# A change to a kernel

A Trainium2 kernel in raw Bass. Each change is traced through the code before it is run; then its result is given, and at the end why.

## The inputs

From the reference program:

~~~python
D_MODEL = 1024
BATCH = 1
SEQ = 256
DEPTH = 2
CTX_LEN = 256
GRID_W = 64
NORM_EPS = 1e-6
N_BRANCHES = 3
GLA_HEADS = 4
GLA_DK = D_MODEL // (2 * GLA_HEADS)
GLA_DV = D_MODEL // GLA_HEADS
GLA_QK = GLA_HEADS * GLA_DK
GLA_V = GLA_HEADS * GLA_DV
GLA_RANK = 16
GLA_TEMP = 16.0
GLA_CHUNK = 64
HEAD_DIM = 128
ATT_Q_HEADS = D_MODEL // HEAD_DIM
ATT_KV_HEADS = ATT_Q_HEADS // 4
ATT_GROUP = ATT_Q_HEADS // ATT_KV_HEADS
ATT_Q = ATT_Q_HEADS * HEAD_DIM
ATT_KV = ATT_KV_HEADS * HEAD_DIM
ROPE_THETA = 10000.0
Q_BLOCK = 128
LRU_WIDTH = D_MODEL
LRU_BLOCKS = 8
LRU_BW = LRU_WIDTH // LRU_BLOCKS
LRU_C = 8.0
LRU_CONV = 4
LRU_CONV_LEFT = 2
D_FF = 2816
FFN_CONV = 3
FFN_CONV_LEFT = 1
IN_SPLITS = (GLA_QK, GLA_QK, GLA_V, GLA_V, GLA_RANK, GLA_RANK,
             ATT_Q, ATT_KV, ATT_KV, LRU_WIDTH, LRU_WIDTH, N_BRANCHES * D_MODEL)
D_IN = 2 * GLA_QK + 2 * GLA_V + 2 * GLA_RANK + ATT_Q + 2 * ATT_KV + 2 * LRU_WIDTH + N_BRANCHES * D_MODEL
~~~

The reference program's inputs, by name, type and shape:

~~~text
x: float32 [1, 256, 1024]
c: float32 [1, 1024]
ctx: float32 [1, 256, 1024]
c_ctx: float32 [1024]
w_ada: float32 [2, 1024, 6144]
b_ada: float32 [2, 6144]
norm_gains: float32 [2, 4, 1024]
w_in: float32 [2, 1024, 9760]
gla_w_decay: float32 [2, 2, 16, 512]
gla_b_decay: float32 [2, 2, 512]
gla_norm_g: float32 [2, 1024]
att_q_norm_g: float32 [2, 128]
att_k_norm_g: float32 [2, 128]
lru_conv_w: float32 [2, 4, 1024]
lru_conv_b: float32 [2, 1024]
lru_w_gates: float32 [2, 2, 2, 8, 128, 128]
lru_b_gates: float32 [2, 2, 2, 1024]
lru_lambda: float32 [2, 2, 1024]
w_branch: float32 [2, 3, 1024, 1024]
w_out: float32 [2, 1024, 1024]
ffn_w_up: float32 [2, 1024, 5632]
ffn_conv_w: float32 [2, 3, 5632]
ffn_conv_b: float32 [2, 5632]
ffn_w_down: float32 [2, 2816, 1024]
~~~

## The kernel

This version passes the check below. Parts that the changes do not touch are left out, as marked.

~~~python
from contextlib import ExitStack
import numpy as np
import concourse.bass as bass
from concourse import mybir
F32 = mybir.dt.float32
F32R = mybir.dt.float32r
I32 = mybir.dt.int32
ALU = mybir.AluOpType
ACT = mybir.ActivationFunctionType
AX_X = mybir.AxisListType.X
P = 128
D_MODEL, SEQ, CTX, DEPTH, GRID_W = 1024, 256, 256, 2, 64
TOK = CTX + SEQ
KT = D_MODEL // P
# ... lines 15 to 20 left out
FT = D_FF // P
UK, UC = 4, 256
RAW, HI, LEAD = 7, 3, 2
# ... lines 24 to 29 left out
NPAR = _at
# ... lines 31 to 48 left out
UNIT, PAIR_UNIT, LAST_UNIT, PAIR_AT = [], {}, {}, {}
# ... lines 50 to 59 left out
for _u, (_, _, _, _, _q) in enumerate(UNIT):
# ... lines 61 to 69 left out
def ada_edges():
    lru, y, up, down = (first_unit(0, n) for n in ("g0", "y", "up", "down"))
# ... lines 72 to 77 left out
RING, RING_W, RING_A = [], {}, {}
# ... lines 79 to 86 left out
class Chain:
    def __init__(self, eng, sem):
        self.eng, self.sem, self.k = eng, sem, 0
    def link(self, ins):
        ins.then_inc(self.sem, 1)
        self.k += 1
        self.eng.wait_ge(self.sem, self.k)
def build(nc, xt, cvec, crow, weights, w_ada, w_ada_rows, w_gate, w_lr, w_dec, params, rope, out):
    with ExitStack() as ctx:
        def sb(name, shape, dt=F32):
            return ctx.enter_context(nc.sbuf_tensor(name, shape, dt))
        def sem(name):
            return ctx.enter_context(nc.semaphore(name))
        ident = sb("ident", [P, P])
        ones = sb("ones", [P, P])
        swap = sb("swap", [P, P])
        keep = sb("keep", [P, 2, P])
        par = sb("par", [P, DEPTH, NPAR])
        cin = sb("cin", [P, KT, 2])
        csil = sb("csil", [P, KT, 2])
        msum = sb("msum", [P, 4, 2])
        mod = sb("mod", [P, DEPTH, 6 * KT, 2])
# ... lines 109 to 115 stand in the diff
        mx = sb("mx", [P, 4, 2])
        nb = sb("nb", [P, 4, 2])
        sums = sb("sums", [P, 4, 2])
        rsum = sb("rsum", [P, 4, 2])
        SLOT = 4 * TOK
        base = -(-nc.sbuf_base // 64) * 64
        slots = (nc.sbuf_usable_end - base) // SLOT
        ctx.enter_context(nc.sbuf_tensor("arena", [P, slots * TOK], F32, align_bytes=64))
        def at(name, slot, shape, dt=F32, extra=0):
            size = 4 * int(np.prod(shape[1:]))
            assert slot * SLOT + extra + size <= slots * SLOT, (name, slot, size, slots)
            return nc.alloc_sbuf_tensor_at(name, shape, dt, offset=base + slot * SLOT + extra)
        def tiles(name, slot, n, dt=F32):
            return at(name, slot, [P, n, TOK], dt)
        X, H, WR, WH, M = 0, 8, 24, 24 + 2 * RAW, 24 + 2 * RAW + 2 * HI
        x = tiles("x", X, KT)
        hh, hl = tiles("hh", H, KT, F32R), tiles("hl", H + KT, KT, F32R)
        y2, sq = tiles("y2", H, KT), tiles("sq", H + KT, KT)
        wraw = [at(f"wraw{i}", WR + 2 * i, [P, UK, UC]) for i in range(RAW)]
        wlo = [at(f"wlo{i}", WR + 2 * i, [P, UK, UC], F32R) for i in range(RAW)]
# ... lines 136 to 144 left out
        nt0 = tiles("nt0", M + 36, KT)
# ... lines 146 to 155 left out
        keT = at("keT", M + 43, [P, 2, TOK // P, P])
        attm = tiles("attm", M + 45, 2)
        go = at("go", M + 47, [P, TOK // P, DV])
        lr = at("lr", M + 49, [P, TOK])
        atts = tiles("atts", M + 50, 1)
        prob = [tiles(f"prob{i}", M + 8 + 2 * i, 2) for i in range(2)]
        probT = [at(f"probT{i}", M + 12 + 2 * i, [P, TOK // P, SEQ]) for i in range(2)]
# ... lines 163 to 165 left out
        arot = [at(f"arot{i}", s_, [P, 2, SEQ]) for i, s_ in enumerate((M + 46, M + 49))]
# ... lines 167 to 169 left out
        l_tr = tiles("l_tr", M + 18, 2)
        l_ti, l_a, l_th = (tiles(n, M + 44 + 2 * i, 2) for i, n in enumerate(("l_ti", "l_a", "l_th")))
        wgate = at("wgate", M + 50, [P, 4, P])
        mh, ml = tiles("mh", M, KT, F32R), tiles("ml", M + 36, KT, F32R)
        SCRATCH = {"out": ((M + 20, M + 22, M + 24), (M + 26, M + 28, M + 30), (H + 8, H + 10, H + 12), M + 32, M + 33),
# ... lines 175 to 182 stand in the diff
        ps = ctx.enter_context(nc.psum_tensor("ps", [P, 8, 512], F32))
        PAIR = [ps[:, 0:2], ps[:, 2:4]]
        PAIR_OUT = [ps[:, 4:6], ps[:, 6:8]]
        KEEP = keep[:].bitcast(I32)
        MOD = [mod[:, l] for l in range(DEPTH)]
        s_in = [sem(f"x_loaded{j}") for j in range(4)]
        s_cin, s_par, s_rope = sem("cond_loaded"), sem("params_loaded"), sem("rope_loaded")
# ... lines 190 to 192 left out
        s_gate = sem("gate_weights_full")
        ada_full = [sem(f"ada_first_full{i}") for i in range(SUBS)]
        s_round, s_rowc = sem("ada_rounds_done"), sem("ada_rows_copied")
        s_red, s_ada = sem("ada_columns_done"), sem("ada_columns_taken")
        taken = [sem("pair0_taken"), sem("pair1_taken")]
# ... lines 198 to 204 stand in the diff
        s_nt, s_hhi, s_hf, s_h = sem("scaled_made"), sem("h_hi_made"), sem("h_full_made"), sem("h_made")
        s_x = sem("x_updated")
        s_sp, s_c4 = sem("softplus_parts_made"), sem("softplus_made")
        s_lrw, s_wdec = sem("lr_weights_loaded"), sem("decay_weights_loaded")
# ... lines 209 to 220 left out
        s_pn, s_pt, s_ptc, s_av = sem("probs_normed"), sem("probs_transposed"), sem("probsT_copied"), sem("att_out_done")
        s_ahi, s_alo = sem("att_hi"), sem("att_lo")
        s_lz, s_ltz, s_lt = sem("lru_logits_done"), sem("lru_logits_taken"), sem("lru_exps_made")
        s_lin, s_ls, s_lh = sem("lru_inputs_made"), sem("lru_sqrt_made"), sem("lru_h_made")
# ... lines 225 to 232 stand in the diff
            return par[:, l, a:b]
        def c0_of(l):
            return 0 if l < DEPTH - 1 else CTX
        def segs_of(c0):
# ... lines 237 to 251 left out
        HSCALE = HD ** -0.5
# ... lines 253 to 264 left out
        def _(sp_):
# ... lines 266 to 279 left out
            for k in range(0, KT, 2):
                sp_.wait_ge(s_x, KT * (2 * DEPTH - 1) + k + 2)
                sp_.dma_start(out[:, k:k + 2], x[:, k:k + 2, CTX:TOK]).then_inc(s_out, 16)
# ... lines 283 to 286 left out
        def _(pool):
            pool.dma_start(cin[:], cvec).then_inc(s_cin, 16)
            pool.dma_start(par[:], params).then_inc(s_par, 16)
            nc.gpsimd.memset(ident[:], 0.0).then_inc(s_const, 1)
# ... lines 291 to 293 left out
            def select(v, op, fill, base, pattern, mult):
                nonlocal made
                pool.wait_ge(s_const, made)
                nc.gpsimd.affine_select(out=v, in_=v, compare_op=op, fill=fill, base=base, pattern=pattern,
                                        channel_multiplier=mult).then_inc(s_const, 1)
# ... lines 299 to 337 left out
        def _(act):
            chain = Chain(act, s_c_act)
            link = chain.link
            A_ = nc.scalar.activation
            def hi(u):
# ... lines 343 to 345 left out
                A_(whi[u % HI][:], wraw[RING_W[u] % RAW][:], ACT.Copy).then_inc(s_hi, 1)
# ... lines 347 to 360 left out
            def branch(l, name, i, f):
                dst, norm = (mixed, 1) if name == "out" else (y2, 3)
                for s in segs_of(c0_of(l)):
                    c = slice(s * CTX, (s + 1) * CTX)
                    ins = A_(dst[:, 2 * i + f, c], PAIR[PAIR_AT[l, name, i] % 2][:, f, c], ACT.Copy,
                             scale=gmod[:, l, norm, 2 * i + f, s:s + 1])
                return ins
            def evac_first(q):
                l, name, i, _, _ = UNIT[PAIR_UNIT[q]]
                c0, pair_, done = c0_of(l), PAIR[q % 2], taken[q % 2]
# ... lines 371 to 373 left out
                if name == "gqk":
                    A_(gqk[:, i, 0, c0:], pair_[:, 0, c0:], ACT.Copy)
                    A_(gqk[:, i, 1, :], pair_[:, 1, :], ACT.Copy).then_inc(done, 1)
                elif name == "gv":
                    A_(gv[:, :, DV * i:DV * (i + 1)], pair_.rearrange("p a (b c) -> p (a b) c", c=256), ACT.Copy)\
                        .then_inc(done, 1)
                elif name == "akv" and i == 0:
                    A_(ak[:], pair_, ACT.Copy).then_inc(done, 1)
                elif name == "akv":
                    A_(av[:], pair_.rearrange("p a (b c) -> p (a b) c", c=256), ACT.Copy).then_inc(done, 1)
                elif name == "aq":
                    A_(aq[:, 2 * i:2 * i + 2, c0:], pair_[:, :, c0:], ACT.Copy).then_inc(done, 1)
                elif name == "lx":
                    for f in range(2):
                        t = 2 * i + f
                        ins = A_(xc[:, t], pair_[:, f], ACT.Identity, scale=pcol(l, "cw")[:, 2 * KT + t:2 * KT + t + 1],
                                 bias=pcol(l, "cb")[:, t:t + 1])
# ... lines 391 to 394 left out
                elif name == "y":
                    ev_free(l, name, i)
                    A_(ev[:, :, c0:], pair_[:, :, c0:], ACT.Gelu_apprx_tanh).then_inc(done, 1)
                elif name in ("g0", "g1", "g2"):
                    ev_free(l, name, i)
                    A_(ev[:, :, c0:], pair_[:, :, c0:], ACT.Tanh, scale=0.5).then_inc(done, 1)
                elif name in ("out", "down"):
                    m = 2 * l + (name == "down")
                    squares, scaled_squares, _ = sums_of[name][min(i, 1)]
                    act.wait_ge(s_gain, 4 * l + (1 if name == "out" else 3) + 1)
                    branch(l, name, i, 0)
                    branch(l, name, i, 1).then_inc(s_yt, 1)
                    if i == 2:
                        act.wait_ge(s_acc, 2 * m + 1)
                    A_(squares[:, :, c0:], pair_[:, :, c0:], ACT.Square).then_inc(done, 1)
# ... lines 410 to 412 left out
                elif name == "up":
# ... lines 414 to 416 left out
                    for f in range(2):
                        t = 2 * i + f
                        ins = A_(fa[j][:, f, c0:], pair_[:, f, c0:], ACT.Identity,
                                 scale=pcol(l, "fw")[:, t + 2 * FT:t + 2 * FT + 1], bias=pcol(l, "fb")[:, t:t + 1])
                    ins.then_inc(s_eva, 1)
            def evac_second(q):
                l, name, i, _, _ = UNIT[PAIR_UNIT[q]]
                c0, two = c0_of(l), slice(2 * i, 2 * i + 2)
                if name == "y":
                    act.wait_ge(s_prod, prod_count(l, "y", i))
                    A_(bh[:, two, c0:], xc[:, two, c0:], ACT.Copy).then_inc(s_evh, 1)
                elif name == "b2":
                    act.wait_ge(s_mix, mix_count(l, "b2", i))
                    A_(mh[:, two, c0:], mixed[:, two, c0:], ACT.Copy, scale=0.5).then_inc(s_evh, 1)
                elif name == "up":
# ... lines 432 to 435 left out
                    A_(fh[:, i, c0:], fa[j][:, 1, c0:], ACT.Copy).then_inc(s_evh, 1)
# ... lines 437 to 440 left out
                if u + LEAD < NU and u + LEAD not in LATE:
                    hi(u + LEAD)
                if q >= 0:
                    evac_second(q)
# ... lines 445 to 450 stand in the diff
                    act.wait_ge(s_gain, 4 * l + gain + 1) if n else act.wait_ge(s_c_gain, 1 + k // 2)
                    act.wait_ge(s_nt, KT * n + k + 1)
                    for dst, done in ((hh, s_hhi), (src, s_hf)):
                        for s in segs_of(c0):
                            c = slice(s * CTX, (s + 1) * CTX)
                            ins = A_(dst[:, k, c], src[:, k, c], ACT.Identity, scale=gmod[:, l, gain, k, s:s + 1],
                                     bias=MOD[l][:, 8 * shift + k, s:s + 1])
                        ins.then_inc(done, 1)
                    if k in ((2, 4) if n else (4, 5)):
                        hi(u0 + (1 + k // 2 if n else k - 2))
            def boundary(l, name):
                m, c0, q = 2 * l + (name == "down"), c0_of(l), PAIR_AT[l, name, 3]
                last, pair_ = m == 2 * DEPTH - 1, PAIR[q % 2]
                squares, scaled_squares, _ = sums_of[name][2]
                branches = (mixed if name == "out" else y2)[:, 6:8, c0:]
                if name == "down":
                    act.wait_ge(s_acc, 2 * m + 2)
                act.wait_ge(s_half, m + 1)
                A_(squares[:, 0, c0:], pair_[:, 0, c0:], ACT.Square).then_inc(s_tsq, 1)
                branch(l, name, 3, 0).then_inc(s_yt, 1)
                if not last:
                    act.wait_ge(s_yt, 4 * m + 4)
                    A_(scaled_squares[:, 0, c0:], branches[:, 0], ACT.Square).then_inc(s_tsq, 1)
                    hi(LATE[m])
                wait_pair_used(act, q)
                A_(squares[:, 1, c0:], pair_[:, 1, c0:], ACT.Square).then_inc(s_sq, 1)
                branch(l, name, 3, 1).then_inc(taken[q % 2], 1)
# ... lines 478 to 488 stand in the diff
                load_first(act, k, 1)
            act.wait_ge(s_cin, 16)
            act.wait_ge(s_ready, READY)
            A_(csil[:], cin[:], ACT.Silu).then_inc(s_csil, 1)
            act.preload_act_table_set(LN_EXP)
            for l in range(DEPTH):
                c0, segs = c0_of(l), segs_of(c0_of(l))
                def softplus():
                    link(A_(sp[:, 0], pcol(l, "lam"), ACT.Abs))
                    link(A_(sp[:, 0], sp[:, 0], ACT.Exp, scale=-1.0))
                    link(A_(sp[:, 0], sp[:, 0], ACT.Ln, bias=one[:]))
                    A_(sp[:, 1], pcol(l, "lam"), ACT.Relu, scale=-1.0).then_inc(s_sp, 1)
                if l == 0:
                    for j in range(2):
# ... lines 503 to 510 stand in the diff
                else:
                    boundary(l - 1, "down")
                make_h(l, 2 * l, nt0, 0)
                softplus()
                u0 = first_unit(l, "gqk")
                def decay_logs(h):
                    n = h + HEADS * l
                    act.wait_ge(s_gz, n + 1)
                    for d in range(2):
                        ins = A_(gl_ke[:, d], ps[:, 4 + d], ACT.Abs, bias=pcol(l, "b_dec")[:, h * 2 + d:h * 2 + d + 1])
                    ins.then_inc(s_ga, 1)
                    act.wait_ge(s_ga, n + 1)
                    link(A_(gl_ke[:], gl_ke[:], ACT.Exp, scale=-1.0))
                    A_(gl_ke[:], gl_ke[:], ACT.Ln, bias=one[:]).then_inc(s_gl, 1)
                def decay_exps(h):
                    n = h + HEADS * l
                    act.wait_ge(s_gc, n + 1)
                    A_(gl_ke[:], gl_ke[:], ACT.Exp, scale=1.0 / TEMP).then_inc(s_ge, 1)
                    A_(gl_ki[:], gl_c[:], ACT.Exp, scale=-1.0 / TEMP).then_inc(s_ge, 1)
                    A_(gl_ep[:], gl_c[:], ACT.Exp, scale=1.0 / TEMP).then_inc(s_ge, 1)
                def keT_copy(h):
                    act.wait_ge(s_keT, h + HEADS * l + 1)
                    A_(keT[:].rearrange("p d t k -> p d (t k)"), ps[:, 6:8], ACT.Copy).then_inc(s_keTc, 1)
                t_first = c0 // P
                def out_squares(h):
# ... lines 536 to 541 left out
                    A_(gstat[:, 1, t_first:], gstat[:, 1, t_first:], ACT.Exp, scale=-0.5).then_inc(s_orstd, 1)
                edge(u0 + 2)
                act.wait_ge(s_lrp, l + 1)
                A_(lr[:], ps[:, 7, :], ACT.Copy).then_inc(s_lr, 1)
# ... lines 546 to 570 left out
                def tile_rstd(t, bank):
# ... lines 572 to 574 left out
                    A_(astat[n % 2][:, 0, c:], ps[:, bank, c:], ACT.Ln, scale=1.0 / HD, bias=eps[:]).then_inc(s_aln, 1)
                    act.wait_ge(s_aln, n + 1)
                    A_(astat[n % 2][:, 0, c:], astat[n % 2][:, 0, c:], ACT.Exp, scale=-0.5).then_inc(s_arstd, 1)
                n0, items = att_items(l)
                def exps(k):
                    g, b = items[k][1], k % 2
                    act.wait_ge(s_nb, n0 + k + 1)
                    for t in range(2):
                        ins = A_(prob[b][:, t, 0:(g + 1) * CTX], ps[:, 4 + t, 0:(g + 1) * CTX], ACT.Exp,
                                 scale=HSCALE, bias=nb[:, b, t:t + 1], accum_out=sums[:, b, t:t + 1])
                    ins.then_inc(s_ex, 1)
                def probT_copy(k):
                    g, b = items[k][1], k % 2
                    act.wait_ge(s_pt, n0 + k + 1)
                    A_(probT[b][:, 0:2 * g + 2], ps[:, 6:8].rearrange("p a (b c) -> p (a b) c", c=SEQ)[:, 0:2 * g + 2],
                       ACT.Copy).then_inc(s_ptc, 1)
                def out_hi(k):
                    h, g = items[k]
                    act.wait_ge(s_av, n0 + k + 1)
                    A_(bh[:, h, g * CTX:(g + 1) * CTX], ps[:, 6, 0:SEQ], ACT.Copy).then_inc(s_ahi, 1)
# ... lines 595 to 650 left out
                def lru_sqrt(n):
                    act.wait_ge(s_lt, BLOCKS * l + n + 1)
                    A_(l_tr[:], l_th[:], ACT.Sqrt, scale=-0.25).then_inc(s_ls, 1)
# ... lines 654 to 688 left out
        def _(dve):
            chain = Chain(dve, s_c_dve)
            link = chain.link
# ... lines 692 to 700 left out
            def take_mod(k):
# ... lines 702 to 705 left out
                V.tensor_tensor(mod[:, 0, t:t + 2, :], msum[:, 0:2],
                                pcol(0, "b_ada")[:, t:t + 2, None].broadcast_to([P, 2, 2]), ALU.add).then_inc(s_ada, 1)
# ... lines 708 to 737 left out
            def evac_first(q):
                l, name, i, _, _ = UNIT[PAIR_UNIT[q]]
                c0, pair_, done, two = c0_of(l), PAIR[q % 2], taken[q % 2], slice(2 * i, 2 * i + 2)
                if name == "lx":
# ... lines 742 to 748 left out
                    ins.then_inc(done, 1)
                elif name == "r":
                    dve.wait_ge(s_rs, 4 * l + i + 1)
                    V.tensor_tensor(gqk[:, i, :, c0:], pair_[:, :, c0:], gqk[:, i, :, c0:], ALU.mult).then_inc(done, 1)
                elif name == "y":
                    wait_pair_taken(dve, l, "y", i)
                    dve.wait_ge(s_lh, BLOCKS * l + 2 * i + 2)
                    V.tensor_tensor(xc[:, two, c0:], ev[:, :, c0:], xc[:, two, c0:], ALU.mult).then_inc(s_prod, 1)
                elif name in ("b0", "b1", "b2"):
                    wait_pair_used(dve, q)
                    wait_pair_taken(dve, l, "g" + name[1], i)
                    dst = mixed[:, two, c0:] if name == "b1" else ev[:, :, c0:]
                    V.scalar_tensor_tensor(dst, ev[:, :, c0:], 1.0, pair_[:, :, c0:], ALU.add, ALU.mult).then_inc(done, 1)
                    if name != "b1":
                        wait_pair_taken(dve, l, name, i)
                        V.tensor_tensor(mixed[:, two, c0:], mixed[:, two, c0:], ev[:, :, c0:], ALU.add).then_inc(s_mix, 1)
                elif name == "up":
# ... lines 766 to 773 left out
                    ins.then_inc(done, 1)
                elif name in ("out", "down") and i < 3:
                    gather_sums(l, name, i)
            def cross(l, name, t0, t1, dst):
                c0, src = c0_of(l), mixed if name == "out" else y2
                return V.tensor_tensor(dst[:, t0 % 2:(t1 - 1) % 2 + 1, c0:], x[:, t0:t1, c0:], src[:, t0:t1, c0:], ALU.mult)
            def gather_sums(l, name, i):
                m, c0, last = 2 * l + (name == "down"), c0_of(l), 2 * l + (name == "down") == 2 * DEPTH - 1
                if not last:
                    dve.wait_ge(s_yt, 4 * m + i + 1)
                    if i == 2:
                        dve.wait_ge(s_acc, 2 * m + 1)
                    cross(l, name, 2 * i, 2 * i + 2, sums_of[name][min(i, 1)][2]).then_inc(s_xy, 1)
# ... lines 787 to 797 left out
                if i == 1:
                    ins.then_inc(s_acc, 1)
# ... lines 800 to 804 left out
                ins.then_inc(s_acc, 1)
            def evac_second(q):
                l, name, i, _, _ = UNIT[PAIR_UNIT[q]]
                c0, two = c0_of(l), slice(2 * i, 2 * i + 2)
                if name == "y":
                    dve.wait_ge(s_evh, split_count(l, name, i))
                    V.tensor_tensor(bl[:, two, c0:], xc[:, two, c0:], bh[:, two, c0:].bitcast(F32), ALU.subtract).then_inc(s_b, 1)
                elif name == "b2":
                    dve.wait_ge(s_evh, split_count(l, "b2", i))
                    V.scalar_tensor_tensor(ml[:, two, c0:], mixed[:, two, c0:], 0.5, mh[:, two, c0:].bitcast(F32),
                                           ALU.mult, ALU.subtract).then_inc(s_b, 1)
                elif name == "up":
                    j = i % 2
                    dve.wait_ge(s_fs, FT * l + i + 1)
                    V.tensor_tensor(fa[j][:, 1, c0:], fs[j][:, 0, c0:], fa[j][:, 1, c0:], ALU.mult).then_inc(s_prod, 1)
# ... lines 820 to 822 left out
            def edge(u):
                q = UNIT[u - 1][4] if u and LAST_UNIT[UNIT[u - 1][4]] == u - 1 else -1
                if q >= 0:
                    evac_first(q)
                if u + LEAD < NU and u + LEAD not in LATE:
                    lo(u + LEAD)
                if u in ADA_AT:
# ... lines 830 to 845 stand in the diff
            def boundary(l, name):
# ... lines 847 to 892 stand in the diff
                            lo(u0 + 1 + (k - 1) // 2)
            V.memset(ones[:], 1.0).then_inc(s_ready, 1)
            V.memset(one[:], 1.0).then_inc(s_ready, 1)
            V.memset(eps[:], EPS).then_inc(s_ready, 1)
            V.memset(csil32[:], 0.0).then_inc(s_ready, 1)
            link(V.memset(scanmask[:], 1.0))
            link(V.memset(scanmask[:, :, 0:1], 0.0))
# ... lines 900 to 903 left out
            for j in (2, 3):
                two = slice(2 * j, 2 * j + 2)
                dve.wait_ge(s_in[j], 16)
                V.tensor_tensor(sq[:, two], x[:, two], x[:, two], ALU.mult).then_inc(s_xs, 1)
            dve.wait_ge(s_sq, 2)
            V.tensor_tensor(sq[:, 0:2], sq[:, 0:2], sq[:, 2:4], ALU.add).then_inc(s_xs, 1)
            dve.wait_ge(s_par, 16)
            for l in range(DEPTH):
                c0, segs = c0_of(l), segs_of(c0_of(l))
                W = TOK - c0
                u0 = first_unit(l, "gqk")
                def softplus():
                    link(V.tensor_scalar(hbias[:], pcol(l, "b_gate"), 0.5, None, ALU.mult))
                    dve.wait_ge(s_sp, l + 1)
                    link(V.tensor_tensor(sp[:, 0], sp[:, 0], sp[:, 1], ALU.add))
                    V.tensor_scalar(sp[:, 1], sp[:, 0], -2.0, None, ALU.mult)
                    V.tensor_scalar(sp[:, 2], sp[:, 0], -4.0, None, ALU.mult).then_inc(s_c4, 1)
                if l:
# ... lines 922 to 928 stand in the diff
                        take_mod(k)
                        dve.wait_ge(s_ada, k + 1)
                        gains(0, 0, k - 1, k + 1).then_inc(s_c_gain, 1)
                        scaled(k - 1)
# ... lines 933 to 954 left out
                    lo(u0 + 2)
                    copy_rows(7)
                    first_low(5)
                    first_gains(7)
# ... lines 959 to 965 stand in the diff
                    n = h + HEADS * l
                    dve.wait_ge(s_ga, n + 1)
                    for d in range(2):
                        ins = V.tensor_scalar(gl_c[:, d], ps[:, 4 + d], pcol(l, "b_dec")[:, h * 2 + d:h * 2 + d + 1], 0.0,
                                              ALU.add, ALU.min)
                    ins.then_inc(s_gm, 1)
                def decay_sums(h):
# ... lines 973 to 975 left out
                    link(V.tensor_tensor(gl_c[:], gl_c[:], gl_ke[:], ALU.subtract))
                    dve.wait_ge(s_mask, 2) if n == HEADS else None
                    mask = scanmask[:].rearrange("p n c -> p (n c)")
                    V.tensor_tensor_scan(gl_c[:, 0], mask, gl_c[:, 0], 0.0, ALU.mult, ALU.add)
                    link(V.tensor_tensor_scan(gl_c[:, 1, ::-1], mask, gl_c[:, 1, ::-1], 0.0, ALU.mult, ALU.add))
                    for d, end in enumerate((CHUNK - 1, 0)):
                        v = chunks(gl_c[:, d])
                        ins = V.tensor_tensor(chunks(gl_ke[:, d]), v[:, :, end:end + 1].broadcast_to([P, NCH, CHUNK]), v,
                                              ALU.subtract)
                    ins.then_inc(s_gc, 1)
                def decayed_k(h):
# ... lines 987 to 990 left out
                    V.tensor_tensor(gl_ke[:], gl_ke[:], k, ALU.mult).then_inc(s_go, 1)
                    dve.wait_ge(s_ge, n * 3 + 2)
                    V.tensor_tensor(gl_ki[:, :, c0:], gl_ki[:, :, c0:], k[:, :, c0:], ALU.mult).then_inc(s_go, 1)
# ... lines 994 to 1000 left out
                def mask_att(h):
# ... lines 1002 to 1013 left out
                    V.tensor_tensor(atts[:, 0, c0:], attm[:, 0, c0:], attm[:, 1, c0:], ALU.add).then_inc(s_attm, 1)
# ... lines 1015 to 1048 left out
                V.memset(attm[:], 0.0).then_inc(s_amz, 1)
# ... lines 1050 to 1077 left out
                def tile_norm(t):
# ... lines 1079 to 1082 left out
                    V.scalar_tensor_tensor(v[:, c:], v[:, c:], gq[:, col:col + 1], astat[n % 2][:, 0, c:],
                                           ALU.mult, ALU.mult).then_inc(s_anorm, 1)
                def tile_rope(t, bank):
# ... lines 1086 to 1091 left out
                    V.tensor_tensor(v, arot[n % 2][:, 0], arot[n % 2][:, 1], ALU.add).then_inc(s_arope, 1)
                n0, items = att_items(l)
                def row_max(k):
# ... lines 1095 to 1097 left out
                    V.tensor_scalar(nb[:, b], mx[:, b], -HSCALE, None, ALU.mult).then_inc(s_nb, 1)
# ... lines 1099 to 1168 left out
                def r_lo(i):
                    two = slice(2 * i, 2 * i + 2)
# ... lines 1171 to 1189 left out
                for u in range(first_unit(l, "y", 1), first_unit(l, "up")):
# ... lines 1191 to 1194 left out
                    if l == 0 and u == first_unit(0, "out", 1):
                        dve.wait_ge(s_ada, SUBS + 6)
                        gains(0, 2).then_inc(s_gain, 1)
                boundary(l, "out")
                for u in range(first_unit(l, "up") + 2, first_unit(l, "down", 3) + DOWN_UNITS):
                    edge(u)
                    if l == 0 and u == first_unit(0, "up", 8):
                        dve.wait_ge(s_ada, SUBS + 8)
                        gains(0, 3).then_inc(s_gain, 1)
                    if l == 0 and u == ADA_FFN[-1]:
                        dve.wait_ge(s_ada, SUBS + ADA_CHUNKS - ADA_FIRST)
                        for n in range(4):
                            gains(1, n).then_inc(s_gain, 1)
            boundary(DEPTH - 1, "down")
        @block.tensor
        def _(pe):
            mm = nc.tensor.matmul
# ... lines 1212 to 1226 left out
            def ready(l, name, i, h):
                if i:
                    return
                if name == "b1":
                    n0, items = att_items(l)
                    pe.wait_ge(s_alo, n0 + len(items) // 2 * (h + 1))
# ... lines 1233 to 1240 left out
            def part(u, k):
                l, name, i, h, q = UNIT[u]
                j, m, c0 = q % 2, UNITS_OF(name), c0_of(l)
                s, dst = RING_W[u] % RAW, PAIR[q % 2]
# ... lines 1245 to 1254 left out
                if name == "gv" or (name, i) == ("akv", 1):
                    rows = (k,) if k < 4 else (2 * k - 8, 2 * k - 7)
                    for r in rows:
                        for x_ in ((x_hi, x_lo) if k < 4 else (x_hi,)):
                            for kk in range(nk):
                                first = h == 0 and k < 4 and kk == 0 and x_ is x_hi and r % 2 == 0
                                ins = mm(dst[:, r // 2, 256 * (r % 2):256 * (r % 2 + 1)],
                                         x_[:, UK * h + kk, r * P:(r + 1) * P], w[:, kk, :], start=first,
                                         stop=h == m - 1 and k >= 4 and kk == nk - 1 and r % 2 == 1,
                                         skip_group_check=True)
# ... lines 1265 to 1279 left out
            def tile_part(u, kk, n, steps):
                l, name, i, h, q = UNIT[u]
                c0, dst, s, k = c0_of(l), PAIR[q % 2], RING_W[u] % RAW, UK * h + kk
# ... lines 1283 to 1313 left out
            def first_pairs(u, n):
# ... lines 1315 to 1337 left out
                    first_rounds(7)
                for s, (p, kk) in enumerate(((0, 0), (0, 1), (1, 0), (0, 2), (1, 1), (0, 3), (1, 2), (1, 3))):
                    tile_part(u + 2 + p, kk, n, (0, 1, 2))
                    if n % 2 == 0 and s == 5:
                        low_rank(n // 2)
# ... lines 1343 to 1371 stand in the diff
                c0, segs = c0_of(l), segs_of(c0_of(l))
                if l == 0:
                    for _ in range(5):
                        mm(ps[:, 4, 0:2 * P], ones[:], keep[:].rearrange("p d c -> p (d c)"), start=True, stop=True)
                    for i, k0 in enumerate((4, 6)):
                        pe.wait_ge(s_xs, i + 1)
                        for k in (k0, k0 + 1):
                            mm(ps[:, 6], ones[:], sq[:, k], start=k == 4, stop=False)
# ... lines 1380 to 1382 left out
                    for k in range(2):
                        ins = mm(ps[:, 6], ones[:], sq[:, k], start=False, stop=k == 1)
                    ins.then_inc(s_stat, 1)
# ... lines 1386 to 1429 left out
                def gla_out(h):
# ... lines 1431 to 1439 left out
                    for t in range(t_first, TOK // P):
                        for d in range(2):
                            for c in (2 * t, 2 * t + 1):
# ... lines 1443 to 1446 left out
                                ins = mm(ps[r, 4 + t // 2, DV * (t % 2):DV * (t % 2 + 1)],
                                         gl_qd[:, d, c * CHUNK:(c + 1) * CHUNK], state[:, d, p], start=False,
                                         stop=d == 1 and t % 2 == 1, tile_position=(0, (c % 2) * CHUNK),
                                         skip_group_check=True)
# ... lines 1451 to 1491 left out
                n0, items = att_items(l)
                def tile_stat(t, bank):
                    n, c = A_TILES * l + t, att_from(l, t)
                    pe.wait_ge(s_asq, n + 1)
                    mm(ps[:, bank, c:], ones[:], asq[n % 2][:, 0, c:], start=True, stop=True).then_inc(s_asd, 1)
                def tile_swap(t, bank):
                    n = A_TILES * l + t
                    pe.wait_ge(s_anorm, n + 1)
                    mm(ps[:, bank, 0:SEQ], swap[:], att_tile(t)[:, CTX:], start=True, stop=True).then_inc(s_arot, 1)
# ... lines 1501 to 1645 left out
        for _, name, i, h, _ in (v for v in UNIT if v[0] == l):
# ... lines 1647 to 1703 left out
~~~

## The check

Each version is built for the chip and then run in the instruction-level simulator with its race detector on. The run must end, and the outputs must be finite and agree with the reference within bounds. A version can fail by a data race, a semaphore race, a deadlock, NaN or inf, wrong values, a read of memory that it has not written, or a refusal by the build. The simulator fills memory that was never written with NaN and refuses most reads of bytes that still belong to an earlier tile. The race detector takes semaphore waits and drains, with what follows from them, as order. Queue order serves between TensorE's matmuls and transposes, except in the row-tile case below; on another engine it does not order a compute instruction's write after an earlier compute instruction's read, whatever the distance. It also counts as data races, when nothing orders them, two engines on one PSUM bank and 32-partition quadrant, reads included; two matmuls from different row tiles of one tiling mode into one bank and quadrant; and two Pool instructions in which different Q7 cores both read or both write the same 16 partitions, the cores being counted from each operand's start partition. A wait on an engine's compute instruction covers its earlier compute instructions. Most reads of SBUF or PSUM bytes last written under another tensor's name are refused, padding included.

## Change 1, to the kernel above

~~~diff
--- before.py
+++ after.py
@@ -109,7 +109,8 @@
         gmod = sb("gmod", [P, DEPTH, 4, KT, 2])
         hbias = sb("hbias", [P, 32])
         sp = sb("sp", [P, 3, 16])
-        ssum = sb("ssum", [P, TOK])
+        ssum = sb("ssum", [P, TOK // P])
+        rstat = sb("rstat", [P, 4, TOK // P])
         g_end = sb("g_end", [P, 2, NCH])
         one, eps = sb("one", [P, 1]), sb("eps", [P, 1])
         gstat = sb("gstat", [P, 2, TOK // P])
@@ -175,8 +176,9 @@
                    "down": ((H + 8, H + 10, H + 12), (H + 14, M + 44, M + 46), (H + 14, M + 44, M + 46), M + 48, M + 49)}
         sums_of = {n: [[tiles(f"{n}_{what}{i}", s_, 2) for what, s_ in zip(("squares", "scaled_squares", "cross"), v[i])]
                        for i in range(3)] for n, v in SCRATCH.items()}
-        root1 = {n: at(f"{n}_root", v[3], [P, TOK]) for n, v in SCRATCH.items()}
-        root2 = {n: at(f"{n}_next_root", v[4], [P, TOK]) for n, v in SCRATCH.items()}
+        root_rows = {n: at(f"{n}_root_rows", v[3], [P, TOK // P, P]) for n, v in SCRATCH.items()}
+        next_root_rows = {n: at(f"{n}_next_root_rows", v[4], [P, TOK // P, P]) for n, v in SCRATCH.items()}
+        first_root = at("first_root", SCRATCH["down"][4], [P, TOK])
         fh, fl = tiles("fh", M, FT, F32R), tiles("fl", M + FT, FT, F32R)
         fa = [tiles(f"fa{i}", M + 2 * FT + 2 * i, 2) for i in range(2)]
         fs = [tiles(f"fs{i}", M + 2 * FT + 4 + i, 1) for i in range(2)]
@@ -198,7 +200,8 @@
         s_csil, s_c32 = sem("cond_silu_made"), sem("padded_cond_made")
         s_crow, s_cond, s_adat = sem("cond_rows_loaded"), sem("cond_rows_silu_made"), sem("ada_tiles_done")
         s_mask = sem("scan_mask_remade")
-        s_sq, s_stat, s_r1, s_r2 = sem("squares_made"), sem("stat_done"), sem("root_made"), sem("next_root_made")
+        s_sq, s_stat, s_r1, s_r2 = sem("squares_made"), sem("stat_done"), sem("root_rows_made"), sem("next_root_rows_made")
+        s_r1c, s_R1, s_R2, s_r0 = sem("root_columns_made"), sem("root_spread"), sem("next_root_spread"), sem("first_root_made")
         s_sqp, s_xy, s_acc = sem("scaled_squares_made"), sem("cross_made"), sem("sums_added")
         s_cs, s_bs, s_S = sem("scaled_squares_summed"), sem("cross_summed"), sem("next_sum_made")
         s_ym, s_gain = sem("branch_scaled"), sem("gains_made")
@@ -225,8 +228,8 @@
         s_c_act, s_c_dve = sem("act_chain"), sem("dve_chain")
         s_out = sem("out_stored")
         s_half, s_xs, s_yt = sem("first_tile_of_last_pair"), sem("x_squares_added"), sem("branch_tiles_made")
-        s_tsq, s_tadd = sem("first_tile_squares"), sem("first_tile_added")
-        s_c_gain, s_S0 = sem("first_gains_made"), sem("first_sum_copied")
+        s_tsq, s_x6 = sem("first_tile_squares"), sem("first_tile_cross")
+        s_c_gain = sem("first_gains_made")
         block = ctx.enter_context(nc.Block())
         def pcol(l, name):
             a, b = PCOLS[name]
@@ -445,6 +448,8 @@
             def root(dst, src, done):
                 link(A_(dst, src, ACT.Ln, scale=1.0 / D_MODEL, bias=eps[:]))
                 A_(dst, dst, ACT.Exp, scale=-0.5).then_inc(done, 1)
+            def spread(dst, i, t0):
+                return A_(dst[:, t0:], rstat[:, i, t0:, None].broadcast_to([P, TOK // P - t0, P]), ACT.Exp, scale=-0.5)
             def make_h(l, n, src, c0):
                 shift, gain, u0 = (3, 2, first_unit(l, "up")) if n % 2 else (0, 0, first_unit(l, "gqk"))
                 for k in range(KT):
@@ -478,11 +483,15 @@
                 if not last:
                     wait_pair_taken(act, l, name, 3)
                     A_(scaled_squares[:, 1, c0:], branches[:, 1], ACT.Square).then_inc(s_sqp, 1)
+                t0 = c0 // P
                 act.wait_ge(s_stat, m + 2)
-                root(root1[name][:, c0:], ps[:, 6, c0:], s_r1)
+                link(A_(rstat[:, 0, t0:], ps[:, 6, t0:TOK // P], ACT.Ln, scale=1.0 / D_MODEL, bias=eps[:]))
+                spread(root_rows[name], 0, t0).then_inc(s_r1, 1)
                 if not last:
+                    A_(rstat[:, 1, t0:], rstat[:, 0, t0:], ACT.Exp, scale=-0.5).then_inc(s_r1c, 1)
                     act.wait_ge(s_S, m + 1)
-                    root(root2[name][:, c0:], ssum[:, c0:], s_r2)
+                    link(A_(rstat[:, 3, t0:], ssum[:, t0:], ACT.Ln, scale=1.0 / D_MODEL, bias=eps[:]))
+                    spread(next_root_rows[name], 3, t0).then_inc(s_r2, 1)
             for j in (2, 3):
                 act.dma_start(x[:, 2 * j:2 * j + 2], xt[:, 2 * j:2 * j + 2]).then_inc(s_in[j], 16)
             for k in range(2):
@@ -503,8 +512,7 @@
                         act.wait_ge(s_in[j], 16)
                         A_(sq[:, 2 * j:2 * j + 2], x[:, 2 * j:2 * j + 2], ACT.Square).then_inc(s_sq, 1)
                     act.wait_ge(s_stat, 1)
-                    root(root2["down"][:], ps[:, 6], s_r2)
-                    A_(ssum[:], ps[:, 6], ACT.Copy).then_inc(s_S0, 1)
+                    root(first_root[:], ps[:, 6], s_r0)
                     for u in range(LEAD):
                         hi(u)
                     act.wait_ge(s_par, 16)
@@ -830,16 +838,20 @@
                     ada_tile(ADA_AT[u])
                 if q >= 0:
                     evac_second(q)
-            def scaled_tile(n, k, src, c0, root_):
-                dve.wait_ge(s_r2, n + 1)
+            def scaled_tile(n, k, src, c0):
                 if n:
+                    dve.wait_ge(s_R2, n)
                     dve.wait_ge(s_x, KT * (n - 1) + k + 1)
-                V.tensor_tensor(src[:, k, c0:], x[:, k, c0:], root_[:, c0:], ALU.mult).then_inc(s_nt, 1)
+                else:
+                    dve.wait_ge(s_r0, 1)
+                root_ = ps[:, 6, c0:] if n else first_root[:, c0:]
+                V.tensor_tensor(src[:, k, c0:], x[:, k, c0:], root_, ALU.mult).then_inc(s_nt, 1)
             def low_tile(n, k, src, c0):
                 dve.wait_ge(s_hf, KT * n + k + 1)
                 V.tensor_tensor(hl[:, k, c0:], src[:, k, c0:], hh[:, k, c0:].bitcast(F32), ALU.subtract).then_inc(s_h, 1)
             def branch_tile(m, k, src, name, c0):
-                V.tensor_tensor(src[:, k, c0:], src[:, k, c0:], root1[name][:, c0:], ALU.mult).then_inc(s_ym, 1)
+                dve.wait_ge(s_R1, m + 1)
+                V.tensor_tensor(src[:, k, c0:], src[:, k, c0:], ps[:, 4, c0:], ALU.mult).then_inc(s_ym, 1)
             def residual_tile(m, k, src, c0):
                 dve.wait_ge(s_ym, KT * m + k + 1)
                 V.tensor_tensor(x[:, k, c0:], x[:, k, c0:], src[:, k, c0:], ALU.add).then_inc(s_x, 1)
@@ -847,46 +859,38 @@
                 m, c0, q = 2 * l + (name == "down"), c0_of(l), PAIR_AT[l, name, 3]
                 u0 = LAST_UNIT[q] + 1
                 src, dst = (mixed, mixed) if name == "out" else (y2, nt0)
-                def add_first_tile(j, ready_, count):
-                    v = sums_of[name][0][j][:, 0, c0:]
-                    dve.wait_ge(ready_, count)
-                    return V.tensor_tensor(v, v, sums_of[name][2][j][:, 0, c0:], ALU.add)
                 dve.wait_ge(s_acc, 2 * m + 2)
                 if m == 2 * DEPTH - 1:
-                    add_first_tile(0, s_tsq, 2 * m + 1).then_inc(s_tadd, 1)
-                    dve.wait_ge(s_r1, m + 1)
+                    dve.wait_ge(s_R1, m + 1)
                     for k in range(0, KT, 2):
                         two = src[:, k:k + 2, c0:]
                         if k == KT - 2:
                             wait_pair_taken(dve, l, name, 3)
-                        V.tensor_tensor(two, two, root1[name][:, None, c0:].broadcast_to([P, 2, TOK - c0]), ALU.mult)\
+                        V.tensor_tensor(two, two, ps[:, 4, None, c0:].broadcast_to([P, 2, TOK - c0]), ALU.mult)\
                             .then_inc(s_ym, 2)
                         dve.wait_ge(s_ym, KT * m + k + 2)
                         V.tensor_tensor(x[:, k:k + 2, c0:], x[:, k:k + 2, c0:], two, ALU.add).then_inc(s_x, 2)
                     return
-                n, root_ = m + 1, root1[name][:, c0:]
+                n, t0 = m + 1, c0 // P
                 h0 = c0_of(l) if name == "out" else 0
-                w = sums_of[name][0][0][:, 1, c0:]
+                w, r = rstat[:, 2, t0:], rstat[:, 1, t0:]
                 dve.wait_ge(s_yt, 4 * m + 4)
-                cross(l, name, 6, 7, sums_of[name][2][2]).then_inc(s_tadd, 1)
-                add_first_tile(0, s_tsq, 2 * m + 1)
-                add_first_tile(1, s_tsq, 2 * m + 2)
-                add_first_tile(2, s_tadd, 2 * m + 1).then_inc(s_tadd, 1)
+                cross(l, name, 6, 7, sums_of[name][2][2]).then_inc(s_x6, 1)
                 lo(LATE[m])
                 wait_pair_taken(dve, l, name, 3)
                 cross(l, name, 7, 8, sums_of[name][2][2]).then_inc(s_xy, 1)
-                dve.wait_ge(s_r1, m + 1)
+                dve.wait_ge(s_r1c, m + 1)
                 dve.wait_ge(s_cs, m + 1)
-                link(V.tensor_tensor(w, ps[:, 7, c0:], root_, ALU.mult))
+                link(V.tensor_tensor(w, ps[:, 7, t0:TOK // P], r, ALU.mult))
                 dve.wait_ge(s_bs, m + 1)
-                link(V.scalar_tensor_tensor(w, ps[:, 5, c0:], 2.0, w, ALU.mult, ALU.add))
-                link(V.tensor_tensor(w, w, root_, ALU.mult))
-                V.tensor_tensor(ssum[:, c0:], w, ssum[:, c0:], ALU.add).then_inc(s_S, 1)
+                link(V.scalar_tensor_tensor(w, ps[:, 5, t0:TOK // P], 2.0, w, ALU.mult, ALU.add))
+                link(V.tensor_tensor(w, w, r, ALU.mult))
+                V.tensor_tensor(ssum[:, t0:], w, ssum[:, t0:], ALU.add).then_inc(s_S, 1)
                 for k in range(KT + 1):
                     if k < KT:
                         branch_tile(m, k, src, name, c0)
                         residual_tile(m, k, src, c0)
-                        scaled_tile(n, k, dst, h0, root2[name])
+                        scaled_tile(n, k, dst, h0)
                     if k:
                         low_tile(n, k - 1, dst, h0)
                         if k - 1 == 2 or k - 1 == 4:
@@ -922,7 +926,7 @@
                     boundary(l - 1, "down")
                 else:
                     def scaled(k):
-                        scaled_tile(0, k, nt0, 0, root2["down"])
+                        scaled_tile(0, k, nt0, 0)
                     def first_low(k):
                         low_tile(0, k, nt0, 0)
                     def first_gains(k):
@@ -959,7 +963,9 @@
                     lo(u0 + 3)
                     first_low(6)
                     first_low(7)
-                    dve.sem_inc(s_gain, 1)
+                    link(V.tensor_tensor(attm[:, 0].rearrange("p (t c) -> p t c", c=P), ps[:, 6].rearrange("p (t c) -> p t c", c=P),
+                                         ident[:, None].broadcast_to([P, TOK // P, P]), ALU.mult))
+                    V.tensor_reduce(ssum[:], attm[:, 0].rearrange("p (t c) -> p t c", c=P), AX_X, ALU.add).then_inc(s_gain, 1)
                 def chunks(v):
                     return v.rearrange("p (n c) -> p n c", c=CHUNK)
                 def decay_min(h):
@@ -1343,29 +1349,55 @@
                     if n == 0 and s == 0:
                         ada_pick(7)
             SUM_BANKS = ((6, 0), (7, 1), (5, 2))
+            def column_sum(v, bank, l, start=False, stop=False):
+                for t in range(c0_of(l) // P, TOK // P):
+                    ins = mm(ps[:, bank, t:t + 1], v[:, t * P:(t + 1) * P], ones[:, 0:1], start=start and t == c0_of(l) // P,
+                             stop=stop and t == TOK // P - 1, skip_group_check=True)
+                return ins
             def early_sum(l, name, bank, j):
-                m, c0 = 2 * l + (name == "down"), c0_of(l)
-                pe.wait_ge(s_tadd, 2 * m + (1 if m == 2 * DEPTH - 1 else 2))
-                mm(ps[:, bank, c0:], ones[:], sums_of[name][0][j][:, 0, c0:], start=True, stop=False)
+                m = 2 * l + (name == "down")
+                pe.wait_ge(s_acc, 2 * m + 2)
+                column_sum(sums_of[name][0][j][:, 0], bank, l, start=True)
+                ready_, n = ((s_tsq, 2 * m + 1), (s_tsq, 2 * m + 2), (s_x6, m + 1))[j]
+                pe.wait_ge(ready_, n)
+                column_sum(sums_of[name][2][j][:, 0], bank, l)
             def last_sum(l, name, bank, j):
-                m, c0 = 2 * l + (name == "down"), c0_of(l)
+                m = 2 * l + (name == "down")
                 ready_, n, done = ((s_sq, 2 + m + 1, s_stat), (s_sqp, 4 * m + 4, s_cs), (s_xy, 4 * m + 4, s_bs))[j]
                 pe.wait_ge(ready_, n)
-                mm(ps[:, bank, c0:], ones[:], sums_of[name][2][j][:, 1, c0:], start=False, stop=True).then_inc(done, 1)
+                column_sum(sums_of[name][2][j][:, 1], bank, l, stop=True).then_inc(done, 1)
+            def spread(rows, bank, l, done):
+                for t in range(c0_of(l) // P, TOK // P):
+                    ins = nc.tensor.transpose(ps[:, bank, t * P:(t + 1) * P], rows[:, t], ident[:])
+                ins.then_inc(done, 1)
+            def keep_on(bank, n):
+                for _ in range(n):
+                    mm(ps[:, bank, :], ones[:], par[:].rearrange("p l n -> p (l n)")[:, 0:512], start=True, stop=True)
             def last_pair(l, name):
                 u = LAST_UNIT[PAIR_AT[l, name, 3]]
-                banks = SUM_BANKS[:1 if 2 * l + (name == "down") == 2 * DEPTH - 1 else 3]
+                m = 2 * l + (name == "down")
                 steps = [(v, k) for ks in ((0, 1, 4), (2, 3, 5)) for v in (u - 1, u) for k in ks]
                 for v, k in steps:
                     part(v, k)
                 pe.wait_ge(s_adat, len(ADA_MIX) if (l, name) == (0, "out") else len(ADA_TILE))
-                for bank, j in banks:
+                early_sum(l, name, *SUM_BANKS[0])
+                last_sum(l, name, *SUM_BANKS[0])
+                if m == 2 * DEPTH - 1:
+                    pe.wait_ge(s_r1, m + 1)
+                    spread(root_rows[name], 4, l, s_R1)
+                    return
+                for bank, j in SUM_BANKS[1:]:
                     early_sum(l, name, bank, j)
+                for bank, j in SUM_BANKS[1:]:
                     last_sum(l, name, bank, j)
-                if len(banks) == 3:
-                    pe.wait_ge(s_par, 16)
-                    for _ in range(5 if c0_of(l) == 0 else 3):
-                        mm(ps[:, 4, :], ones[:], par[:].rearrange("p l n -> p (l n)")[:, 0:512], start=True, stop=True)
+                pe.wait_ge(s_r1, m + 1)
+                spread(root_rows[name], 4, l, s_R1)
+                pe.wait_ge(s_par, 16)
+                keep_on(6, 1)
+                pe.wait_ge(s_r2, m + 1)
+                spread(next_root_rows[name], 6, l, s_R2)
+                pe.wait_ge(s_S, m + 1)
+                keep_on(7, 1)
             pe.wait_ge(s_ready, READY)
             pe.wait_ge(s_const, CONSTS)
             for l in range(DEPTH):
~~~

### Trace

1. Hunks in diff order.
 - `ssum` shrinks from [P,512] to [P,4]; `rstat` [P,4,4] is new.
 - `root1`/`root2` become `root_rows`/`next_root_rows` [P,4,128] in the same slots. `first_root` sits at M+49.
 - Semaphores: `s_r1c, s_R1, s_R2, s_r0, s_x6` arrive; `s_tadd, s_S0` go.
 - ACT gains `spread`; the end of `boundary` works on columns.
 - Startup root goes to `first_root`, and the bank 6 copy to `ssum` is gone.
 - DVE tile helpers read banks 4 and 6; `add_first_tile` goes; the next sum is formed on [P,4-t0].
 - DVE takes the diagonal of bank 6 through `attm` into `ssum`, carrying the `s_gain` increment.
 - PE sums become one-column matmuls, then transposes to banks 4 and 6, and `keep_on` on 6 and 7.

2. Column sums. `mm(ps[:, bank, t:t + 1], v[:, t*P:(t+1)*P], ones[:, 0:1])` has K=128, M=128, N=1, all F32, so row p of column t holds the sum of token 128t+p. Does one `start` suffice? For l=0, t=0 starts and clears the bank's bits over all four quadrants; t=1,2,3 find clear bits and overwrite. The second and third `column_sum` calls find set bits and add. For l=1 the start falls at t=2, and only columns 2,3 are read later (`ps[:, 6, t0:TOK // P]`). This is the first idiom that the Trainium skill's PSUM page gives: `first_mm` once per bank, disjoint columns.

3. Is a contribution lost with `add_first_tile` gone? The old sum was sums[0][:,0] plus sums[2][:,0], then sums[2][:,1] by matmul. The new one adds the same three terms. Waits for m=0: `s_acc`≥2, `s_tsq`≥1 or 2, `s_x6`≥1, then `s_sq`≥3, `s_sqp`≥4, `s_xy`≥4. For m=3: `s_acc`≥8, and `s_tsq`≥7, where three earlier boundaries gave 6. `s_xy` still gets four per boundary, because tile 6's cross goes to `s_x6`.

4. "down" has v[1] and v[2] at the same slots. ACT waits `s_acc, 2 * m + 2` before writing squares2, and DVE waits the same before `cross`. PE reads only index 0 and index 2 names. No stale name is read.

5. Root. ACT: Ln to `rstat[:,0]`, linked, then `spread` fills rows[p,t,:] with r(128t+p). The PE transpose gives out[c,p] = rows[p,c] = r(128t+p) on every partition c, the layout that `branch_tile` wants. `ident` is F32, and PE waits `s_const` first. Each transpose covers 128 columns of one bank, with nothing accumulating.

6. Next sum. `rstat[:,1]` comes after the linked Ln and increments `s_r1c`; DVE waits `s_r1c`≥m+1. w = S7·r, + 2·S5, ·r, + old `ssum`: the same formula on columns. Each link orders w. Only one input of each instruction is PSUM, as the Trainium skill's PSUM page requires.

7. Reuse of small buffers over boundaries. `rstat[:,1]` rewritten by ACT at m+1: the DVE read at m precedes `s_S`, on which ACT waited. `ssum` rewritten by DVE at m+1: the ACT read at m precedes `s_r2`, PE waits that, and DVE waits `s_R2`. `rstat[:,0]` and `rstat[:,3]` have ACT links between uses. w has DVE links. All ordered.

8. Can the engines block in a circle? PE: bank 6 sum → `s_stat`; banks 7 and 5 early sums need `s_tsq`, `s_x6`; last sums give `s_cs`, `s_bs`; only then `s_r1`, `s_r2`, `s_S`. ACT issues `s_sqp` before waiting `s_stat`, and `s_r1`, `s_r1c` before waiting `s_S`. DVE issues `s_x6`, `s_xy` before `s_r1c`, and `s_S` before `s_R1`. No cycle. In the last boundary PE needs only `s_r1`, and DVE needs `s_R1`.

9. Counts: `s_r2` no longer has a startup increment, so m=0 gives 1 and PE waits 1. `s_R2` at n=m+1 matches. `s_r0` gets 1.

10. PSUM banks. `keep_on(6,1)` follows the `s_r1` wait, so ACT's Ln of bank 6 is over. `keep_on(7,1)` follows `s_S`, so the bank 7 and bank 5 reads are over. DVE reads bank 4 (branch) and 6 (scaled) through k=7. Does PE write those banks meanwhile? The next matmuls use pairs in banks 0-3 and the low-rank product uses 7. Later bank 4-7 work follows the `s_h` of tile 7, which DVE issues after both reads. ACT's `make_h` stays in SBUF.

11. `spread(root_rows, 4)` at m=0,1,2 takes the place of the old bank 4 warm matmuls. At m=3 bank 4 is new; its last DVE reads at m=2 precede the `s_h` that the up matmuls need.

12. Startup diagonal. DVE reads bank 6 late, after `first_low(7)`. ACT's read of bank 6 finished before `s_r0`, which DVE waited for. `ident` is ordered through PE's `s_const`, `s_stat` and `s_r0`. The sum is replicated over rows, so the diagonal gives S(128t+p). PE's next use of bank 6 is the `keT` transposes, which depend on `decayed_k`, later on DVE. Bank use by the ada rounds is in left-out lines.

13. `attm` as scratch, M+45: `keT` ends at M+44, `nt0` at M+43, `first_root` is M+49. The multiply is linked before the reduce. Is the later write of `attm` ordered after the reduce's read? `decay_sums` has links before `mask_att`, and such a wait covers the reduce. `V.memset(attm[:], 0.0)` comes after left-out lines. The `if l:` branch holds only the boundary, so DVE's `softplus()`, whose first instruction is linked, must be called after the reduce. Whether that is before the memset is not printed.

14. Slots: `next_root_rows` "down" shares M+49 with `lr` and `first_root`; PE transposes all the rows before the low-rank product that leads to the `lr` copy. Rows t0: are written and the same rows read. SBUF use falls.

15. Weighing: arithmetic, counts, bank order and names close. The riskiest new access is the startup read of `attm[:, 0]` by the reduce against the later memset; a DVE link such as the one in `softplus` closes it, with the exact position unprinted. The forecast is a pass, with a data race as the remaining alternative.

Verdict before the run: it passes the check (chance of passing: 73 in 100).

### Result

The version passed the check. It also gave the right result on a Trainium2 chip.

## Why change 1 passed

A near version failed with a data race:

~~~text
RaceCondition: Single-core race (core 0)
READ(hl_51) without proper synchronization with prior op WRITE(sq_53) which is DVE instruction #59, but this READ is only synchronized with DVE instructions through #58.
Prior Instruction I-4049 : DVE TensorTensor out=[dt.float32@sq_53_set:[[4096, 128], [1, 512]]] in=[dt.float32@ps_set+3072:[[4096, 128], [1, 512]], dt.float32@ident_set:[[128, 128], [0, 4], [1, 128]]] op=AluOpType.mult  update:S[dve_chain]++1
[cut]
~~~

From that version to this one:

~~~diff
--- before.py
+++ after.py
@@ -964,7 +964,7 @@
                     first_low(6)
                     first_low(7)
-                    link(V.tensor_tensor(sq[:, 0].rearrange("p (t c) -> p t c", c=P), ps[:, 6].rearrange("p (t c) -> p t c", c=P),
+                    link(V.tensor_tensor(attm[:, 0].rearrange("p (t c) -> p t c", c=P), ps[:, 6].rearrange("p (t c) -> p t c", c=P),
                                          ident[:, None].broadcast_to([P, TOK // P, P]), ALU.mult))
-                    V.tensor_reduce(ssum[:], sq[:, 0].rearrange("p (t c) -> p t c", c=P), AX_X, ALU.add).then_inc(s_gain, 1)
+                    V.tensor_reduce(ssum[:], attm[:, 0].rearrange("p (t c) -> p t c", c=P), AX_X, ALU.add).then_inc(s_gain, 1)
                 def chunks(v):
                     return v.rearrange("p (n c) -> p n c", c=CHUNK)
~~~

The place most easily broken is the scratch for the startup diagonal of bank 6. The product is written after `first_low(6)` and `first_low(7)`, when every `hl` tile is finished and about to be read as a matmul operand.

`hl` and `sq` both start at slot `H + KT`, so `sq[:, 0]` is the same 2 KiB per partition as `hl[:, 0]`. The near version wrote the product to `sq[:, 0]`. Its message pairs READ(hl_51) with WRITE(sq_53), the DVE `mult` of `ps` by `ident`. The read was ordered only through DVE #58, while the product is #59. Its `link` makes only DVE wait. #58 is likely the last `low_tile`, with its `s_h` increment. Making the reader wait for the product as well would still leave low part 0 overwritten (not run).

In this version the product goes to `attm[:, 0]`, slot M+45 = 89. `hl` covers slots 16 to 23, `nt0` ends at M+43, `keT` covers M+43 and M+44, and `first_root` is at M+49, so no live tile is hit. The `link` also orders the product before the reduce.

The deciding rule comes from the message and the code's layout: a finished operand may not be overwritten through an alias while its reader waits only for the earlier write and nothing orders the overwrite after the read.

The trace in hindsight. Step 13 decided it: it places `attm` at M+45, clear of `nt0`, `keT` and `first_root`. It does not name `hl`, the tile that the near version destroyed, so the main reason for that placement is missing, and step 15 ranks the later memset above it. Steps 10, 12 and 13 rested on left-out lines: the later uses of banks 4 to 7, the ada rounds, and the waits before `V.memset(attm[:], 0.0)`. The pass settles those doubts for the simulator; the chip run separately gave the right result.

To carry over. When a change adds a scratch write late in a stage, compute its slot range and compare it with every aliased tile that is already finished but still to be read by another engine. Then check that the new write is ordered after the reader's last read of any such tile that it overlaps.
